# A change to a kernel

A Trainium2 kernel in raw Bass. Each change is traced through the code before it is run; then its result is given, and at the end why.

## The inputs

From the reference program:

~~~python
D_MODEL = 1024
BATCH = 1
SEQ = 512
DEPTH = 1
RET_HEADS = 4
RET_DK = 64
RET_DV = 128
RET_CHUNK = 128
DSA_HEADS = 8
DSA_KV_HEADS = 2
DSA_HD = 64
IDX_HEADS = 8
IDX_HD = 64
TOPK_MAX = 256
Q_BLOCK = 128
N_EXPERTS = 32
TOP_K = 4
D_EXPERT = D_MODEL
SWIGLU_LIMIT = 7.0
SWIGLU_ALPHA = 1.702
MOE_BLOCK = 128
EPS = 1e-6
RET_W = RET_HEADS * RET_DV
DSA_W = DSA_HEADS * DSA_HD
MIX_W = RET_W + DSA_W
IN_SPLITS = (RET_HEADS * RET_DK,
             RET_HEADS * RET_DK,
             RET_W,
             RET_W,
             DSA_HEADS * DSA_HD,
             DSA_KV_HEADS * DSA_HD,
             DSA_KV_HEADS * DSA_HD,
             IDX_HEADS * IDX_HD,
             IDX_HD,
             IDX_HEADS)
IN_COLS = sum(IN_SPLITS)
kernel_name = 'hybrid_retention_dsa_moe_layer'
_drawn_inputs = setup_inputs
def setup_inputs(seed: int = 0) -> dict:
    key = jax.random.key(seed)
    ks = jax.random.split(key, 16)
    f32 = jnp.float32
    def nrm(k, shape, scale):
        return jax.random.normal(k, shape, f32) * scale
    return {
        'x': nrm(ks[0], (BATCH, SEQ, D_MODEL), 1.0),
        'c': nrm(ks[1], (BATCH, D_MODEL), 1.0),
        'ada_w': nrm(ks[2], (DEPTH, D_MODEL, 6 * D_MODEL), 0.5 * D_MODEL ** -0.5),
        'ada_b': nrm(ks[3], (DEPTH, 6 * D_MODEL), 0.02),
        'norm1_g': 1.0 + nrm(ks[4], (DEPTH, D_MODEL), 0.02),
        'w_in': nrm(ks[5], (DEPTH, D_MODEL, IN_COLS), D_MODEL ** -0.5),
        'mix_scale': 1.0 + nrm(ks[6], (DEPTH, MIX_W), 0.02),
        'w_o': nrm(ks[7], (DEPTH, MIX_W, D_MODEL), MIX_W ** -0.5),
        'norm2_g': 1.0 + nrm(ks[8], (DEPTH, D_MODEL), 0.02),
        'router_w': nrm(ks[9], (DEPTH, D_MODEL, N_EXPERTS), D_MODEL ** -0.5),
        'router_b': nrm(ks[10], (DEPTH, N_EXPERTS), 0.01),
        'w_gu': nrm(ks[11], (DEPTH, N_EXPERTS, D_MODEL, 2 * D_EXPERT), D_MODEL ** -0.5),
        'b_gu': nrm(ks[12], (DEPTH, N_EXPERTS, 2 * D_EXPERT), 0.01),
        'w_down': nrm(ks[13], (DEPTH, N_EXPERTS, D_EXPERT, D_MODEL), D_EXPERT ** -0.5),
        'b_down': nrm(ks[14], (DEPTH, N_EXPERTS, D_MODEL), 0.01),
        'final_g': 1.0 + nrm(ks[15], (D_MODEL,), 0.02),
    }
def setup_inputs(seed=0):
    import zlib
    import numpy as np
    out = dict(_drawn_inputs(seed))
    spreads = {}
    factors = {'norm1_g': 3.105,
     'mix_scale': 6.937,
     'norm2_g': 11.527,
     'router_b': 21.462,
     'b_gu': 43.538,
     'b_down': 180.167,
     'final_g': 22.802}
    for name, (base, spread) in spreads.items():
        noise = np.random.default_rng([zlib.crc32(name.encode()), seed]).standard_normal(out[name].shape)
        drawn = base * np.exp(spread * noise) if base else spread * noise
        out[name] = __import__('jax').numpy.asarray(drawn.astype(out[name].dtype))
    for name, factor in factors.items():
        out[name] = (out[name] * factor).astype(out[name].dtype)
    return out
~~~

## The kernel

This version passes the check below. Parts that the changes do not touch are left out, as marked.

~~~python
import math
from contextlib import ExitStack
import numpy as np
import concourse.bass as bass
from concourse import mybir
ALU = mybir.AluOpType
ACT = mybir.ActivationFunctionType
AX = mybir.AxisListType
F32 = mybir.dt.float32
F32R = mybir.dt.float32r
BF16 = mybir.dt.bfloat16
I32 = mybir.dt.int32
U32 = mybir.dt.uint32
P = 128
D = 1024
S = 512
T = S // P
KD = D // P
EPS = 1e-6
RH, RDV = 4, 128
AH, AG, HD = 8, 2, 64
# ... lines 22 to 24 left out
K = 4
# ... lines 26 to 36 left out
SLOT = 2048
SLOTS = 6
SEQUENCE = "A" * 8 + "WWWBBBWBWBBW" + "BWBBW" * 2 + "BBWBWB" + "OOOO"
LOAD_A, LOAD_W, LOAD_B, LOAD_O = [[n for n, m in enumerate(SEQUENCE) if m == which] for which in "AWBO"]
# ... lines 41 to 46 left out
A_VEC = 0
A_HT = A_VEC + 1
# ... lines 49 to 53 left out
A_AK = A_SC + 3 * IH
A_AV = A_AK + 1
A_AQ = A_AV + 1
# ... lines 57 to 74 stand in the diff
RET_FROM = 5
SPLIT_EVERY = 3
H_DVE = 5
def build(nc, x, c, ada_w, ada_b, norm1_g, w_in, mix_scale, w_o, norm2_g, router_w, router_b,
# ... lines 79 to 83 left out
    xn2_dram = nc.dram_tensor("xn2_rows", (S, D), F32, kind="Internal").ap()
    g_dram = nc.dram_tensor("g_rows", (2, D), F32, kind="Internal").ap()
    y_dram = nc.dram_tensor("expert_rows", (S * K, D), F32, kind="Internal").ap()
    ctx = ExitStack()
    with ctx:
        def sb(name, shape, dt=F32):
            return ctx.enter_context(nc.sbuf_tensor(name, shape, dt))
        def sem(name):
            return ctx.enter_context(nc.semaphore(name))
        banks = ctx.enter_context(nc.psum_tensor("bank", [P, 4096], F32))
        bank = [banks[:, 512 * i:512 * i + 512] for i in range(8)]
        ring = sb("ring", [P, SLOTS * SLOT])
        xs = sb("xs", [P, T, D])
        AREA = 18440
        area = sb("area", [P, AREA])
        area_at = nc.sbuf_base - 4 * AREA
        def view(at, *dims):
            n = int(np.prod(dims))
            assert at + n <= AREA, (at, dims)
            v = area[:, at:at + n]
            if len(dims) == 2:
                v = v.rearrange("p (a b) -> p a b", a=dims[0])
            if len(dims) == 3:
                v = v.rearrange("p (a b c) -> p a b c", a=dims[0], b=dims[1])
            return v
        iqT = view(0, 4, S)
        rqT, rkT = view(0, 2, S), view(1024, 2, S)
        ikT = view(2048, S)
        akT = view(2560, S)
# ... lines 113 to 125 stand in the diff
        pr = view(9760, 4, 2, S)
        NEG_AT = [0, 128, 384, 768]
        neg = view(13856, 1280)
        rel = view(15136, 3, S)
# ... lines 130 to 132 left out
        decay = view(15136, RH, S)
        sq = view(17184, 512)
        g_row = view(17408, D)
# ... lines 136 to 153 left out
        ident = sb("ident", [P, P])
        ones = sb("ones", [P, P])
# ... lines 156 to 158 left out
        after = dist[:, P:2 * P]
# ... lines 160 to 165 left out
        vecT = sb("vecT", [P, 72])
        cs = sb("cs", [P, KD])
        csig = sb("csig", [P, KD])
        sc_c = sb("sc_c", [P, KD])
        modA = sb("modA", [P, 16])
        modB = sb("modB", [P, 16])
        a1 = sb("a1", [P, KD])
        a2 = sb("a2", [P, KD])
# ... lines 174 to 201 left out
        e_hi = sb("e_hi", [P, PARTS, SLOT], F32R)
        e_lo_at = [nc.sbuf_base, nc.sbuf_base + 4 * SLOT, area_at, area_at + 4 * SLOT]
        e_lo = [nc.alloc_sbuf_tensor_at(f"e_lo{n}", [P, SLOT], F32R, offset=at) for n, at in enumerate(e_lo_at)]
        act_hi = nc.alloc_sbuf_tensor_at("act_hi", [P, KD, P], F32R, offset=area_at + 4 * 5632)
        act_lo = nc.alloc_sbuf_tensor_at("act_lo", [P, KD, P], F32R, offset=area_at + 4 * 6656)
        with ExitStack() as first:
            h_lo = first.enter_context(nc.sbuf_tensor("h_lo", [P, KD, S], F32R))
            h_hi = first.enter_context(nc.sbuf_tensor("h_hi", [P, KD, S], F32R))
        ring_more = sb("ring_more", [P, 2 * SLOT])
        with ExitStack() as second:
            hT = second.enter_context(nc.sbuf_tensor("hT", [P, KD, S], F32))
# ... lines 213 to 219 stand in the diff
        hot32 = routes[:, 1024:1152].rearrange("p (t e) -> p t e", e=E)
        tabT = routes[:, 1280:1408]
# ... lines 222 to 227 left out
        landed = [sem(f"landed{i}") for i in range(SLOTS)]
        raw_in = [sem(f"raw_in{i}") for i in range(SLOTS)]
# ... lines 230 to 236 stand in the diff
        dve_full, dve_taken = sem("dve_full"), sem("dve_taken")
        dve_step, act_step, pool_step = sem("dve_step"), sem("act_step"), sem("pool_step")
# ... lines 239 to 242 left out
        mod_full = sem("mod_full")
        affine_ready = sem("affine_ready")
        rel_added, rgsig_ready = sem("rel_added"), sem("rgsig_ready")
        decay_raw, decay_ready = sem("decay_raw"), sem("decay_ready")
        g_bias_in, g_stored = sem("g_bias_in"), sem("g_stored")
# ... lines 248 to 278 left out
        def slot(n):
            s = n % SLOTS
            return ring[:, s * SLOT:(s + 1) * SLOT]
# ... lines 282 to 303 left out
        def abank(j):
            return bank[j % 3]
        def hbank(k):
            return bank[1 + k % 7]
        def dbank(j):
            return bank[3] if j == D_RG + T - 1 else bank[4 + j % 3]
        class Opening:
            def __init__(self, i):
                self.i, self.n0 = i, CHUNKS * i
            def at(self, c):
# ... lines 314 to 316 left out
            def landed(self, c):
                s = self.raw_slot(c)
                return raw_in[s], 16 * ((self.n0 + c + 4) // SLOTS + (1 if s >= 4 else 0))
        class Later:
            def __init__(self, i):
                self.i = i
            def at(self, c):
# ... lines 324 to 326 left out
            def landed(self, c):
# ... lines 328 to 336 left out
        def _(sp):
            sp.dma_start(cs[:], c.rearrange("o (p k) -> p (o k)", p=P)).then_inc(small_in, 16)
            sp.dma_start(vec_in[0:48, :], ada_b.rearrange("o (j p) -> (o j) p", p=P)).then_inc(small_in, 16)
            sp.dma_start(vec_in[48:56, :], norm1_g.rearrange("o (j p) -> (o j) p", p=P)).then_inc(small_in, 16)
            sp.dma_start(vec_in[56:64, :], norm2_g.rearrange("o (j p) -> (o j) p", p=P)).then_inc(small_in, 16)
            sp.dma_start(vec_in[64:72, :], mix_scale.rearrange("o (j p) -> (o j) p", p=P)).then_inc(small_in, 16)
            for t in range(T):
                sp.dma_start(xs[:, t, :], x[t * P:(t + 1) * P, :]).then_inc(x_in[t], 16)
            def load(n, dst, src):
                sp.dma_start(dst, src).then_inc(landed[n % SLOTS], 16)
# ... lines 347 to 349 left out
            WIN_COLS = [None, 2304, 2560, 2048, None, None, 0, 256, 1024, 1280, 512, 768]
            def slot_free(n):
                which = SEQUENCE[n]
# ... lines 353 to 360 stand in the diff
                if i == 0:
                    d = wcols(n, 136)
                    sp.dma_start(d[:, :, 0:64], win[:, :, 2816:2880]).then_inc(key_in, 16)
                    sp.dma_start(d[:, :, 64:128], win[:, :, 2816:2880]).then_inc(key_in, 16)
                    load(n, d[:, :, 128:136], win[:, :, 2880:2888])
                elif i in (4, 5):
                    d = wcols(n)
                    for a in range(2):
                        for b in range(2):
                            at = 1536 + PAIRS[2 * (i - 4) + a][b] * HD
                            q = sp.dma_start(d[:, :, (2 * a + b) * HD:(2 * a + b + 1) * HD],
                                             win[:, :, at:at + HD])
                            if (a, b) == (1, 1):
                                q.then_inc(landed[n % SLOTS], 16)
                            else:
                                q.then_inc(query_in[i - 4], 16)
                else:
                    at = WIN_COLS[i]
                    load(n, wcols(n), win[:, :, at:at + 256])
            for n, which in enumerate(SEQUENCE):
                if n >= SLOTS:
                    slot_free(n - SLOTS)
                if which == "A":
                    k = LOAD_A.index(n)
                    load(n, slot(n), ada[:, k, 0:2048])
# ... lines 386 to 392 stand in the diff
                    load(n, slot(n).rearrange("p (k n) -> p k n", k=2), wo[:, 2 * i:2 * i + 2, :])
            def gu_chunk(period, c, e):
                s = period.raw_slot(c)
                sp.dma_start(raw(s), w_gu[e, c * P:(c + 1) * P, :]).then_inc(raw_in[s], 16)
            def down_chunk(period, c, q, e):
                s = period.raw_slot(c)
                src = w_down[e, 2 * q * P:(2 * q + 2) * P, :].rearrange("(p k) n -> p k n", k=2)
                sp.dma_start(raw(s).rearrange("p (k n) -> p k n", k=2), src).then_inc(raw_in[s], 16)
            def raw_free(period, c):
                sp.wait_ge(lo_ready, period.at(c) - (SLOTS - 1))
            def opening(i, e):
                period = Opening(i)
                for c in range(GU):
# ... lines 406 to 412 stand in the diff
                        sp.wait_ge(dve_full, D_["o31"] + 1)
                    gu_chunk(period, c, e)
# ... lines 415 to 431 left out
            sp.wait_ge(tables_ready, 1)
# ... lines 433 to 442 left out
            sp.wait_ge(all_scattered, 1)
# ... lines 444 to 447 left out
            for n in range(2 * T):
                t, cols = n // 2, half_cols(n)
                sp.wait_ge(out_ready, n + 1)
                sp.dma_start(out[t * P:(t + 1) * P, cols], xs[:, t, cols]).then_inc(out_done, 16)
            sp.wait_ge(out_done, 16 * 2 * T)
        @block.gpsimd
        def _(pool):
            steps = [0]
            def done(ins):
                steps[0] += 1
                ins.then_inc(pool_step, 1)
                pool.wait_ge(pool_step, steps[0])
# ... lines 460 to 462 left out
            done(nc.gpsimd.affine_select(out=ident[:], in_=ones[:], compare_op=ALU.is_equal, fill=0.0, base=0,
# ... lines 464 to 466 left out
            done(nc.gpsimd.iota(dist[:], pattern=[[1, S]], base=-384, channel_multiplier=-1,
                                allow_small_or_imprecise_dtypes=True))
            done(nc.gpsimd.iota(tok4[:], pattern=[[P * K, T], [1, K]], base=1, channel_multiplier=K,
                                allow_small_or_imprecise_dtypes=True))
            for b in range(4):
# ... lines 472 to 494 stand in the diff
            for h in range(RH):
                pool.wait_ge(decay_raw, 2 + h)
                nc.gpsimd.affine_select(out=decay[:, h, 0:P], in_=decay[:, h, 0:P], compare_op=ALU.is_ge, fill=0.0,
                                        base=0, pattern=[[1, P]], channel_multiplier=-1).then_inc(decay_ready, 1)
            done(nc.gpsimd.affine_select(out=after, in_=ones[:], compare_op=ALU.is_gt, fill=0.0, base=0,
# ... lines 500 to 502 left out
            done(nc.gpsimd.memset(q_mod, 0.0))
            for off in (-64, -32, 0, 32, 64, 96):
# ... lines 505 to 513 stand in the diff
            pool.wait_ge(values_taken, 4)
            pool.dma_start(rw, router_w.rearrange("(k p) e -> p k e", p=P)).then_inc(router_in, 16)
            pool.dma_start(rb[:], router_b[0].partition_broadcast(P)).then_inc(router_in, 16)
# ... lines 517 to 520 left out
            pool.dma_start(g2_row, g_dram[1].partition_broadcast(P)).then_inc(last_rows_in, 16)
            pool.dma_start(fg_row, final_g.partition_broadcast(P)).then_inc(last_rows_in, 16)
# ... lines 523 to 532 left out
            def choose_bias(sel, at, ready):
                pool.tensor_copy(sel[:], hot96[:, at].broadcast_to((96, P))).then_inc(ready, 1)
# ... lines 535 to 592 left out
        def _(a):
            steps = [0]
            def done(ins):
                steps[0] += 1
                ins.then_inc(act_step, 1)
                a.wait_ge(act_step, steps[0])
            def copy(dst, src, scale=1.0):
                return nc.scalar.activation(dst, src, ACT.Copy, scale=scale)
# ... lines 601 to 603 left out
            nc.scalar.activation(csig[:], cs[:], ACT.Sigmoid).then_inc(csig_ready, 1)
# ... lines 605 to 608 left out
            copy(nmax[:, 0, 0:1], ident[:, 0:1]).then_inc(y_ready, 1)
            nc.scalar.activation(rt[:, 0:T], ss[:, 0:T], ACT.Sqrt, scale=1.0 / D, bias=epsc[:]).then_inc(rms_root, 1)
            a.wait_ge(rms_inv, 1)
            for t in range(T):
                copy(xn[:, t, :], xs[:, t, :], ri[:, t:t + 1]).then_inc(xn_ready, 1)
# ... lines 614 to 630 stand in the diff
                    if h // 2 in (4, 5):
                        a.wait_ge(query_in[h // 2 - 4], 48)
                if h >= AHEAD:
                    a.wait_ge(*half_done(h - AHEAD))
                copy(split_half(w_hi, h), w_half(h)).then_inc(w_hi_ready, 1)
            w_hi_part(0)
            w_hi_part(1)
            a.wait_ge(affine_ready, 1)
            for k in range(KD):
                j = A_HT + k
                a.wait_ge(act_full, j + 1)
                if k < H_DVE:
                    affine(h_hi[:, k, :], hbank(k)[:], a1[:, k:k + 1], modA[:, k:k + 1]).then_inc(act_taken, 1)
                else:
                    affine(h_whole[k], hbank(k)[:], a1[:, k:k + 1], modA[:, k:k + 1]).then_inc(act_taken, 1)
                    a.wait_ge(act_taken, j + 1)
                    copy(h_hi[:, k, :], h_whole[k]).then_inc(h_hi_ready, 1)
            for h in range(2, AHEAD):
                w_hi_part(h)
            def take(j, dst, scale=1.0, src=None):
                a.wait_ge(act_full, j + 1)
                copy(dst, abank(j)[:] if src is None else src, scale).then_inc(act_taken, 1)
# ... lines 653 to 660 left out
            for n in range(3 * IH):
                t = 1 + n // IH
                a.wait_ge(act_full, A_SC + n + 1)
                if n >= 3:
                    a.wait_ge(rel_added, n - 2)
                nc.scalar.activation(rel[:, n % 3, 0:(t + 1) * P], abank(A_SC + n)[:, 0:(t + 1) * P],
                                     ACT.Relu).then_inc(act_taken, 1)
            take(A_AK, akT)
            w_hi_part(10)
            take(A_AV, avT)
            w_hi_part(11)
            for m in range(4):
                if m == 0:
                    a.wait_ge(scales_ready, AH)
                take(QUERY[m], aqT[:, m, :], q_scale[:, m:m + 1])
                w_hi_part(12 + m)
                if m == 0:
                    take(A_VT, av, 1.0, abank(A_VT)[:].rearrange("p (t n) -> p t n", t=T))
# ... lines 679 to 690 stand in the diff
                    a.wait_ge(dve_taken, D_RG + t - 1)
                nc.scalar.activation(rel[:, t % 2, :], dbank(D_RG + t)[:], ACT.Sigmoid).then_inc(rgsig_ready, 1)
            a.wait_ge(rel_added, 3 * IH)
            sigmoid_rg(0)
            sigmoid_rg(1)
# ... lines 696 to 701 stand in the diff
            for h in range(RH):
                nc.scalar.activation(decay[:, h, :], decay[:, RH - 1, :], ACT.Exp,
                                     scale=LOG_G[h]).then_inc(decay_raw, 1)
            for h in range(RH):
                b = bank[3 + 4 * (h % 2)]
                a.wait_ge(ro_full, h + 1)
                for n in range(T):
# ... lines 709 to 714 stand in the diff
                    a.wait_ge(logits_taken, 2 * i + b + 1)
                    p = pr[:, i % 4, b, 0:w]
                    nc.scalar.activation(p, p, ACT.Exp, scale=-1.0, bias=nmax[:, i % 4, b:b + 1],
                                         accum_out=psum_[:, i % 4, b:b + 1]).then_inc(prob_ready, 1)
            def turned(i):
                q, t = divmod(i, T)
# ... lines 721 to 723 left out
                copy(prT[:, 2 * (q % 2), 0:t + 1, t * P:(t + 1) * P],
                     bank[4][:, 0:(t + 1) * P].rearrange("p (m n) -> p m n", n=P)).then_inc(turned_even, 1)
            def values_out(half):
                a.wait_ge(values_full, 2 * half + 2)
                for n in range(2):
                    k = 4 + 2 * n + half
                    copy(hT[:, k, :], bank[6 + n][:], vecT[:, 64 + k:65 + k]).then_inc(values_taken, 1)
            def retention_out(k):
                j = A_MIX + k
                a.wait_ge(act_full, j + 1)
                copy(hT[:, k, :], abank(j)[:], vecT[:, 64 + k:65 + k]).then_inc(act_taken, 1)
# ... lines 735 to 747 left out
            def normal(t):
# ... lines 749 to 753 left out
                copy(xn2[:, t, :], xs[:, t, :], ri[:, t:t + 1]).then_inc(xn2_ready, 1)
            def h2(t):
                for half in range(2):
                    j = A_H2 + 2 * t + half
                    a.wait_ge(act_full, j + 1)
# ... lines 759 to 851 left out
        def _(pe):
            def free(j):
                if j >= 3:
                    pe.wait_ge(act_taken, j - 2)
            def dfree(j):
                if j >= 3 and j != D_RG + T - 1:
                    pe.wait_ge(dve_taken, j - 2)
            def have(n):
                pe.wait_ge(landed[n % SLOTS], 16 * (n // SLOTS + 1))
# ... lines 861 to 874 stand in the diff
                    mm = pe.transpose(hbank(k)[:, t * P:(t + 1) * P], xn[:, t, k * P:(k + 1) * P], ident[:])
                mm.then_inc(act_full, 1)
            def exact(o, left_hi, left_lo, right_hi, right_lo, first, last):
                pe.matmul(o, left_hi, right_hi, start=first, stop=False)
# ... lines 879 to 884 stand in the diff
                for k in range(KD):
                    if h == 0:
                        pe.wait_ge(h_lo_ready, k + 1)
                    mm = exact(abank(j)[0:width, :], wh[:, k, :], wl[:, k, :], h_hi[:, k, :], h_lo[:, k, :],
                               k == 0, k == KD - 1)
                mm.then_inc(act_full, 1)
# ... lines 891 to 895 left out
            pe.wait_ge(act_taken, A_IW + 1)
            for t in range(T):
                mm = pe.transpose(abank(A_IT)[:, t * IH:(t + 1) * IH], iwT[:, t * P:(t + 1) * P], ident[0:IH, 0:IH])
            mm.then_inc(act_full, 1)
            pe.wait_ge(act_taken, A_IQ + 4)
            for n in range(3 * IH):
# ... lines 902 to 905 left out
                pe.matmul(abank(j)[:, 0:(t + 1) * P], iqT[lo:lo + HD, h // 2, t * P:(t + 1) * P],
                          ikT[lo:lo + HD, 0:(t + 1) * P], start=True, stop=True).then_inc(act_full, 1)
# ... lines 908 to 910 left out
            free(A_VT)
            pe.wait_ge(act_taken, A_AV + 1)
            for t in range(T):
                mm = pe.transpose(abank(A_VT)[:, t * P:(t + 1) * P], avT[:, t * P:(t + 1) * P], ident[:])
            mm.then_inc(act_full, 1)
            for m in range(1, 4):
                by_feature(QUERY[m], 8 + m)
            for m in range(2):
# ... lines 919 to 924 stand in the diff
                    kk = slice(k * P, (k + 1) * P)
                    mm = exact(o.rearrange("p (s n) -> p s n", s=2), h_hi[:, k, rows], h_lo[:, k, rows],
# ... lines 927 to 932 stand in the diff
                    if c == 1:
                        mm.then_inc(dve_full, 1)
# ... lines 935 to 956 stand in the diff
                for m in range(T):
                    j = D_RS + h * T + m
                    dfree(j)
                    pe.matmul(dbank(j)[:, 0:RS_W[m]], rkT[lo:lo + HD, h // 2, m * P:(m + 1) * P],
                              rqT[lo:lo + HD, h // 2, m * P:S], start=True, stop=True).then_inc(dve_full, 1)
                b = bank[3 + 4 * (h % 2)]
# ... lines 963 to 969 stand in the diff
                        at = RS_AT[m] + (n - m) * P
                        mm = pe.matmul(b[:, n * P:(n + 1) * P], rs[:, h % 2, at:at + P],
                                       rv[:, m, h * P:(h + 1) * P], start=(m == 0), stop=(m == n))
                mm.then_inc(ro_full, 1)
            def logits(i):
                q, t = divmod(i, T)
# ... lines 976 to 992 left out
            def values(q):
# ... lines 994 to 997 left out
                for m in range(T):
                    for b, h in enumerate(PAIRS[q]):
                        at = HD * (h % 2)
# ... lines 1001 to 1003 left out
            def turn_retention(k):
# ... lines 1005 to 1008 left out
                mm.then_inc(act_full, 1)
            pe.wait_ge(act_taken, A_RV + 2 * T)
            pe.wait_ge(ro_taken, RH)
            pe.wait_ge(dve_taken, D_RS + T * RH)
# ... lines 1013 to 1039 left out
            def turn_rows(t):
                pe.wait_ge(xn2_ready, t + 1)
                for half in range(2):
                    j = A_H2 + 2 * t + half
                    free(j)
                    for q in range(4):
                        at = (4 * half + q) * P
# ... lines 1047 to 1136 left out
            def down(period, c0):
# ... lines 1138 to 1145 left out
                for n in range(DN):
                    c = c0 + n
                    pe.wait_ge(lo_ready, period.at(c) + 1)
                    for k in range(2):
                        kk = 2 * n + k
# ... lines 1151 to 1209 left out
        def _(v):
            steps = [0]
            def done(ins):
                steps[0] += 1
                ins.then_inc(dve_step, 1)
# ... lines 1215 to 1250 stand in the diff
            for k in range(KD):
                if k < H_DVE:
                    v.wait_ge(act_taken, A_HT + k + 1)
                    ts(h_whole[k], hbank(k)[:], a1[:, k:k + 1], modA[:, k:k + 1], ALU.mult,
                       ALU.add).then_inc(h_copied, 1)
# ... lines 1256 to 1258 left out
                tt(h_lo[:, k, :], h_whole[k], h_hi[:, k, :].bitcast(F32), ALU.subtract).then_inc(h_lo_ready, 1)
            for h in range(2, 10):
                w_lo_part(h)
            for n in range(3 * IH):
# ... lines 1263 to 1265 left out
                v.wait_ge(act_taken, A_SC + n + 1)
                stt(out=o, in0=rel[:, n % 3, 0:w], scalar=iw[:, t, h:h + 1],
                    in1=future[:, S - w:S] if h == 0 else o, op0=ALU.mult, op1=ALU.add).then_inc(rel_added, 1)
                v.wait_ge(rel_added, n + 1)
            def lo(period, c):
                v.wait_ge(hi_ready, period.at(c) + 1)
                tt(e_lo[c % PARTS][:], raw(period.raw_slot(c)), e_hi[:, c % PARTS, :].bitcast(F32),
                   ALU.subtract).then_inc(lo_ready, 1)
            def x_rest(i):
                for half in range(2):
                    v.wait_ge(xhi_ready, i * 2 + (half + 1))
                    at = slice(4 * half, 4 * half + 4)
                    tt(x_lo[:, at, :], xgT[:, at, :], x_hi[:, at, :].bitcast(F32), ALU.subtract).then_inc(xlo_ready, 1)
            def act_rest(i):
                for half in range(2):
                    v.wait_ge(ahi_ready, i * 2 + (half - 1))
                    at = slice(4 * half, 4 * half + 4)
                    tt(act_lo[:, at, :], bank[6 + half].rearrange("p (k n) -> p k n", k=4),
                       act_hi[:, at, :].bitcast(F32), ALU.subtract).then_inc(alo_ready, 1)
            for t in range(1, T):
                w = (t + 1) * P
                o = score[:, SC_AT[t]:SC_AT[t] + w]
                for r in range(N_SEL // 8):
                    h, rest = divmod((t - 1) * (N_SEL // 8) + r, SPLIT_EVERY)
                    if rest == 1 and h + 10 < W_HALVES:
                        w_lo_part(h + 10)
                    cur = o if r == 0 else work[:, 0:w]
                    done(nc.vector.max(mx8[:], cur))
# ... lines 1294 to 1315 stand in the diff
                    v.wait_ge(ro_full, h - 1)
                for m in range(T):
                    j = D_RS + h * T + m
                    v.wait_ge(dve_full, j + 1)
                    tt(rs[:, h % 2, RS_AT[m]:RS_AT[m] + RS_W[m]], dbank(j)[:, 0:RS_W[m]],
                       decay[:, h, 0:RS_W[m]], ALU.mult).then_inc(dve_taken, 1)
            def biased(i):
                q, t = divmod(i, T)
# ... lines 1324 to 1333 left out
            def normalised(i):
# ... lines 1335 to 1338 left out
                for b in range(2):
                    p = pr[:, i % 4, b, 0:w]
                    ts(p, p, pinv[:, i % 4, b:b + 1], None, ALU.mult).then_inc(norm_ready, 1)
            def turned(i):
                q, t = divmod(i, T)
                v.wait_ge(turned_full, 2 * i + 2)
                if q >= 2:
                    v.wait_ge(values_full, q - 1)
# ... lines 1347 to 1352 stand in the diff
                    biased(i)
                if i == RET_FROM:
                    v.wait_ge(ro_summed, 1)
                    done(nc.vector.reciprocal(ri[:], rt[:]))
                for r in range(2 * (i - RET_FROM), 2 * (i - RET_FROM) + 2):
                    if 0 <= r < T * RH:
                        o = rgs[:, r // RH, (r % RH) * P:(r % RH + 1) * P]
                        stt(out=o, in0=ro[:, r // RH, r % RH, :], scalar=ri[:, r:r + 1], in1=o,
                            op0=ALU.mult, op1=ALU.mult).then_inc(ret_ready, 1)
# ... lines 1362 to 1366 left out
            def residual(t, q):
                j = D_[f"o{t}{q}"]
                o = xs[:, t, q * 512:(q + 1) * 512]
                v.wait_ge(dve_full, j + 1)
                tt(tmp, dbank(j)[:], g_row[:, q * 512:(q + 1) * 512], ALU.mult).then_inc(dve_taken, 1)
                v.wait_ge(dve_taken, j + 1)
                tt(o, o, tmp, ALU.add).then_inc(x2_ready, 1)
# ... lines 1374 to 1377 left out
            def choose(t):
                j = D_[f"l{t}"]
                v.wait_ge(dve_full, j + 1)
                tt(lgt[:, t, :], dbank(j)[:, 0:E], rb[:], ALU.add).then_inc(dve_taken, 1)
                v.wait_ge(dve_taken, j + 1)
# ... lines 1383 to 1388 left out
                nc.vector.tensor_reduce(hot32[:, t, :], o.rearrange("p k e -> p e k"), AX.X,
                                        ALU.add).then_inc(hot_ready, 1)
            def place(t):
                c4 = slice(t * K, (t + 1) * K)
                j = D_[f"c{t}"]
                v.wait_ge(dve_full, j + 1)
# ... lines 1395 to 1408 left out
                at = (t % 2) * K
# ... lines 1410 to 1567 left out
~~~

## The check

Each version is built for the chip and then run in the instruction-level simulator with its race detector on. The run must end, and the outputs must be finite and agree with the reference within bounds. A version can fail by a data race, a semaphore race, a deadlock, NaN or inf, wrong values, a read of memory that it has not written, or a refusal by the build. The simulator fills memory that was never written with NaN and refuses most reads of bytes that still belong to an earlier tile. The race detector takes semaphore waits and drains, with what follows from them, as order. Queue order serves between TensorE's matmuls and transposes, except in the row-tile case below; on another engine it does not order a compute instruction's write after an earlier compute instruction's read, whatever the distance. It also counts as data races, when nothing orders them, two engines on one PSUM bank and 32-partition quadrant, reads included; two matmuls from different row tiles of one tiling mode into one bank and quadrant; and two Pool instructions in which different Q7 cores both read or both write the same 16 partitions, the cores being counted from each operand's start partition. A wait on an engine's compute instruction covers its earlier compute instructions. Most reads of SBUF or PSUM bytes last written under another tensor's name are refused, padding included.

## Change 1, to the kernel above

~~~diff
--- before.py
+++ after.py
@@ -57,18 +57,18 @@
 A_VT = A_AQ + 1
 A_RQ = A_VT + 4
 A_RK = A_RQ + 2
-A_RV = A_RK + 2
-A_MIX = A_RV + 2 * T
+A_M0 = A_RK + 2
+A_RV = A_M0 + 1
+A_M1 = A_RV + 2 * T
+A_MIX = A_M1 + 1
 A_H2 = A_MIX + RH
 D_RG = 0
-D_GROW = D_RG + T
-D_RS = D_GROW + 4
+D_RS = D_RG + T
 D_WO = D_RS + T * RH
 AFTER_MIX = [f"o{t}{q}" for t in range(T - 1) for q in range(2)] + ["l0", "o30", "c0", "l1", "o31"]
 AFTER_MIX += ["c1", "l2", "l3", "c2", "c3"]
 D_ = {name: D_WO + n for n, name in enumerate(AFTER_MIX)}
 W_HALVES = 24
-B_POOL = [n for n in range(2 * KD) if n % 2 or n >= 12]
 PAIRS = [(q, 4 + (q ^ 1)) for q in range(4)]
 STEPS = 4 * T
 TURN_LAG, VALUE_LAG = 3, 5
@@ -113,13 +113,13 @@
         aqT = view(3072, 4, S)
         rv = view(5120, T, 512)
         rgs = view(7168, T, 512)
+        g_bias, mrow, g_vals = view(9760, S), view(12320, 2, S), view(13344, S)
         av = view(9216, T, 128)
         iw = view(9728, T, IH)
         iwT = view(16672, S)[0:IH, :]
         avT = view(7168, S)
         xn = view(3072, T, D)
         h_whole = [view(0 if k < 4 else 7168, 4, S)[:, k % 4, :] for k in range(KD)]
-        acc = view(9760, 4096)
         RS_W = [S - P * m for m in range(T)]
         RS_AT = [sum(RS_W[:m]) for m in range(T)]
         rs = view(9760, 2, sum(RS_W))
@@ -213,7 +213,6 @@
             ro = hT[:, 0:4, :].rearrange("p t (h e) -> p t h e", h=RH)
         x_hi = sb("x_hi", [P, KD, P], F32R)
         x_lo = sb("x_lo", [P, KD, P], F32R)
-        g_vals, g_bias = ring[0:1, 4 * SLOT:5 * SLOT], ring[0:1, 5 * SLOT:6 * SLOT]
         routes = sb("routes", [P, 1736])
         hot = routes[:, 0:512].rearrange("p (n e) -> p n e", e=E)
         hotC = routes[:, 512:640].rearrange("p (n e) -> p n e", e=E)
@@ -230,7 +229,8 @@
         hi_ready, lo_ready, chunk_used = sem("hi_ready"), sem("lo_ready"), sem("chunk_used")
         xhi_ready, xlo_ready = sem("xhi_ready"), sem("xlo_ready")
         ada_used = sem("ada_used")
-        rest_scaled, rest_used = sem("rest_scaled"), [sem("rest_used_even"), sem("rest_used_odd")]
+        silu_ready, rest_used, mrow_ready = sem("silu_ready"), sem("rest_used"), sem("mrow_ready")
+        g_ready = sem("g_ready")
         w_hi_ready, w_lo_ready, rg_half = sem("w_hi_ready"), sem("w_lo_ready"), sem("rg_half")
         wo_used = sem("wo_used")
         act_full, act_taken = sem("act_full"), sem("act_taken")
@@ -353,8 +353,7 @@
                 if which == "A":
                     sp.wait_ge(ada_used, LOAD_A.index(n) + 1)
                 elif which == "B":
-                    k, half = divmod(LOAD_B.index(n), 2)
-                    sp.wait_ge(rest_used[half], k + 1)
+                    sp.wait_ge(rest_used, LOAD_B.index(n) + 1)
                 elif which == "W":
                     sp.wait_ge(w_lo_ready, 2 * LOAD_W.index(n) + 2)
             def w_in_load(i, n):
@@ -386,7 +385,7 @@
                 elif which == "W":
                     w_in_load(LOAD_W.index(n), n)
                 elif which == "B":
-                    k, half = divmod(LOAD_B.index(n), 2)
+                    half, k = divmod(LOAD_B.index(n), KD)
                     load(n, slot(n), ada[:, k, 2048 * (half + 1):2048 * (half + 2)])
                 else:
                     i = LOAD_O.index(n)
@@ -406,7 +405,7 @@
                     if i > 0 or c >= SLOTS:
                         raw_free(period, c)
                     elif c == 0:
-                        sp.wait_ge(g_stored, 16)
+                        sp.wait_ge(rest_used, 2 * KD)
                     elif 2 <= c < 5:
                         sp.wait_ge(wo_used, c - 1)
                     elif c == 5:
@@ -472,23 +471,15 @@
                 done(nc.gpsimd.iota(eid[32 * b:32 * b + 32, :], pattern=[[0, 1]], base=0, channel_multiplier=1,
                                     allow_small_or_imprecise_dtypes=True))
             nc.gpsimd.memset(flag[0:32, :], 0.0).then_inc(consts_ready, 1)
-            done(nc.gpsimd.memset(acc[:, 2048:4096], 0.0))
             for m, pair in enumerate(PAIRS):
                 for b, h in enumerate(pair):
                     nc.gpsimd.memset(q_scale[HD * b:HD * b + HD, m:m + 1],
                                      HD ** -0.5 / SLOPE[h]).then_inc(scales_ready, 1)
                     pool.wait_ge(scales_ready, 2 * m + b + 1)
-            for i, n in enumerate(B_POOL):
-                k, half = n // 2, n % 2
-                o = acc[:, 2048 * half:2048 * half + 2048]
-                pool.wait_ge(rest_scaled, i + 1)
-                if k > 0:
-                    pool.wait_ge(rest_used[half], k)
-                nc.gpsimd.tensor_tensor(o, slot(LOAD_B[n]), o, ALU.add).then_inc(rest_used[half], 1)
-            pool.wait_ge(rest_used[0], KD)
-            pool.wait_ge(rest_used[1], KD)
-            pool.dma_start(g_bias[:, 0:D], ada_b[0:1, 2 * D:3 * D]).then_inc(g_bias_in, 16)
-            pool.dma_start(g_bias[:, D:2 * D], ada_b[0:1, 5 * D:6 * D]).then_inc(g_bias_in, 16)
+            for g in range(4):
+                at = (2 * D, 2 * D + 512, 5 * D, 5 * D + 512)[g]
+                pool.dma_start(g_bias[32 * g:32 * g + 32, :],
+                               ada_b[0, at:at + 512].partition_broadcast(32)).then_inc(g_bias_in, 16)
             pool.wait_ge(dve_taken, D_RG + T)
             nc.gpsimd.iota(decay[:, RH - 1, :], pattern=[[1, S]], base=0, channel_multiplier=-1,
                            allow_small_or_imprecise_dtypes=True).then_inc(decay_raw, 1)
@@ -505,9 +496,11 @@
                 done(nc.gpsimd.affine_select(out=q_mod, in_=q_mod, compare_op=ALU.not_equal, fill=1.0,
                                              base=off, pattern=[[1, 96]], channel_multiplier=-1))
             nc.gpsimd.memset(flag[0:32, :], 0.0).then_inc(late_consts, 1)
-            pool.wait_ge(dve_taken, D_GROW + 4)
-            pool.dma_start(g_dram.rearrange("(o a) d -> o (a d)", o=1), g_vals).then_inc(g_stored, 16)
-            pool.wait_ge(g_stored, 16)
+            pool.wait_ge(g_ready, 2)
+            for g in range(4):
+                pool.dma_start(g_dram[g // 2:g // 2 + 1, (g % 2) * 512:(g % 2) * 512 + 512],
+                               g_vals[32 * g:32 * g + 1, :]).then_inc(g_stored, 16)
+            pool.wait_ge(g_stored, 64)
             pool.wait_ge(ro_taken, RH)
             pool.dma_start(g_row, g_dram[0].partition_broadcast(P)).then_inc(g1_in, 16)
             pool.wait_ge(act_taken, A_MIX + RH)
@@ -614,17 +607,9 @@
             j = A_VEC
             a.wait_ge(act_full, j + 1)
             copy(vecT[:], abank(j)[:, 0:72]).then_inc(act_taken, 1)
-            def rest_scale(low, high):
-                for n in B_POOL:
-                    k, r = n // 2, LOAD_B[n]
-                    if low < r < high:
-                        a.wait_ge(landed[r % SLOTS], 16 * (r // SLOTS + 1))
-                        copy(slot(r), slot(r), sc_c[:, k:k + 1]).then_inc(rest_scaled, 1)
             def w_hi_part(h):
                 n = LOAD_W[h // 2]
                 if h % 2 == 0:
-                    if h > 0:
-                        rest_scale(LOAD_W[h // 2 - 1], n)
                     a.wait_ge(landed[n % SLOTS], 16 * (n // SLOTS + 1))
                     if h == 0:
                         a.wait_ge(key_in, 32)
@@ -679,12 +664,20 @@
             for m in range(2):
                 take(A_RQ + m, rqT[:, m, :])
                 w_hi_part(16 + m)
+            def rows_out_of_bank(half):
+                a.wait_ge(rest_used, KD * (half + 1))
+                copy(mrow[:, half, :], bank[7][:]).then_inc(mrow_ready, 1)
+            def turned_rows(half):
+                j = (A_M0, A_M1)[half]
+                src = abank(j).rearrange("p (j g r) -> p g j r", j=4, r=32)[:, 2 - 2 * half:4 - 2 * half, :, 0]
+                take(j, modB[:, 8 * half:8 * half + 8].rearrange("p (g j) -> p g j", g=2), 1.0, src)
+            rows_out_of_bank(0)
             for m in range(2):
                 take(A_RK + m, rkT[:, m, :], HD ** -0.5)
                 w_hi_part(18 + m)
+            turned_rows(0)
             for h in range(20, W_HALVES):
                 w_hi_part(h)
-            rest_scale(LOAD_W[-1], len(SEQUENCE))
             def sigmoid_rg(t):
                 a.wait_ge(dve_full, D_RG + t + 1)
                 if t >= 2:
@@ -696,6 +689,7 @@
             for c in range(2):
                 for t in range(T):
                     take(A_RV + c * T + t, rv[:, t, 256 * c:256 * c + 256], 1.0, abank(A_RV + c * T + t)[:, 0:256])
+            rows_out_of_bank(1)
             sigmoid_rg(2)
             sigmoid_rg(3)
             a.wait_ge(decay_raw, 1)
@@ -709,6 +703,8 @@
                     done(nc.scalar.activation(sq[:, 0:P], b[:, n * P:(n + 1) * P], ACT.Square,
                                               accum_out=ss[:, n * RH + h:n * RH + h + 1]))
                 copy(ro[:, :, h, :], b[:].rearrange("p (t e) -> p t e", t=T)).then_inc(ro_taken, 1)
+                if h == 0:
+                    turned_rows(1)
             def probs(i):
                 w = (i % T + 1) * P
                 for b in range(2):
@@ -861,14 +857,38 @@
             pe.wait_ge(consts_ready, 1)
             pe.wait_ge(small_in, 16 * 5)
             pe.transpose(abank(A_VEC)[:, 0:72], vec_in, ident[0:72, 0:72]).then_inc(act_full, 1)
+            def mod_rows(b, n, k, used):
+                have(n)
+                for g in range(4):
+                    mm = pe.matmul(b[32 * g:32 * g + 32, :], sc_c[:, k:k + 1].broadcast_to((P, 32)),
+                                   slot(n)[:, 512 * g:512 * g + 512], start=(k == 0), stop=(k == KD - 1))
+                mm.then_inc(used, 1)
+                return mm
+            def rest_rows(low, high):
+                for i, n in enumerate(LOAD_B):
+                    if low < n < high:
+                        if i == KD:
+                            pe.wait_ge(mrow_ready, 2)
+                        mod_rows(bank[7], n, i % KD, rest_used)
+            def rest_turned(half):
+                j = (A_M0, A_M1)[half]
+                pe.wait_ge(mrow_ready, 2 + half)
+                free(j)
+                for q in range(4):
+                    mm = pe.transpose(abank(j)[:, q * P:(q + 1) * P], mrow[:, half, q * P:(q + 1) * P], ident[:])
+                mm.then_inc(act_full, 1)
+            pe.wait_ge(act_taken, A_VEC + 1)
+            pe.wait_ge(silu_ready, 1)
+            for k in range(KD // 2):
+                mod_rows(bank[0], LOAD_A[k], k, ada_used)
             pe.wait_ge(xn_ready, T)
             for k in range(KD):
                 if k == KD - 1:
-                    pe.wait_ge(act_taken, A_VEC + 1)
-                    pe.wait_ge(ada_used, KD)
-                    for m in range(16):
-                        mm = pe.matmul(bank[0][:, m:m + 1], acc[:, m * P:(m + 1) * P], ones[:, 0:1], start=True,
-                                       stop=True)
+                    for kk in range(KD // 2, KD):
+                        mod_rows(bank[0], LOAD_A[kk], kk, ada_used)
+                    pe.wait_ge(mrow_ready, 1)
+                    for q in range(4):
+                        mm = pe.transpose(bank[0][:, q * P:(q + 1) * P], mrow[:, 0, q * P:(q + 1) * P], ident[:])
                     mm.then_inc(mod_full, 1)
                     pe.wait_ge(h_copied, 1)
                 for t in range(T):
@@ -879,6 +899,8 @@
                 pe.matmul(o, left_hi, right_lo, start=False, stop=False)
                 return pe.matmul(o, left_lo, right_hi, start=False, stop=last)
             def by_feature(j, h, width=P):
+                if h % 2 == 0 and h > 0:
+                    rest_rows(LOAD_W[h // 2 - 1], LOAD_W[h // 2])
                 pe.wait_ge(w_lo_ready, h + 1)
                 free(j)
                 wh, wl = split_half(w_hi, h), split_half(w_lo, h)
@@ -919,6 +941,7 @@
                 by_feature(A_RQ + m, 12 + m)
             for m in range(2):
                 by_feature(A_RK + m, 14 + m)
+            rest_turned(0)
             def by_token(o, h, t):
                 pair, rows = slice(h % AHEAD, h % AHEAD + 2), slice(t * P, (t + 1) * P)
                 for k in range(KD):
@@ -927,6 +950,7 @@
                                w_hi[:, pair, kk], w_lo[:, pair, kk], k == 0, k == KD - 1)
                 return mm
             for c in range(2):
+                rest_rows(LOAD_W[7 + c], LOAD_W[8 + c])
                 pe.wait_ge(w_lo_ready, 16 + 2 * c + 2)
                 for t in range(T):
                     mm = by_token(dbank(D_RG + t)[:, 256 * c:256 * c + 256], 16 + 2 * c, t)
@@ -935,22 +959,13 @@
                 if c == 0:
                     mm.then_inc(rg_half, 1)
             for c in range(2):
+                rest_rows(LOAD_W[9 + c], LOAD_W[10 + c])
                 pe.wait_ge(w_lo_ready, 20 + 2 * c + 2)
                 for t in range(T):
                     j = A_RV + c * T + t
                     free(j)
                     by_token(abank(j)[:, 0:256], 20 + 2 * c, t).then_inc(act_full, 1)
-            pe.wait_ge(rest_used[0], KD)
-            pe.wait_ge(rest_used[1], KD)
-            for m in range(16):
-                mm = pe.matmul(bank[7][:, m:m + 1], acc[:, 1024 + m * P:1024 + (m + 1) * P], ones[:, 0:1],
-                               start=True, stop=True)
-            mm.then_inc(mod_full, 1)
-            for n, at in enumerate((0, 512, 3072, 3584)):
-                j = D_GROW + n
-                dfree(j)
-                pe.matmul(dbank(j)[0:1, :], ones[:, 0:1], acc[:, at:at + 512], start=True,
-                          stop=True).then_inc(dve_full, 1)
+            rest_rows(LOAD_W[-1], len(SEQUENCE))
             pe.wait_ge(act_taken, A_RV + 2 * T)
             for h in range(RH):
                 lo = HD * (h % 2)
@@ -963,7 +978,7 @@
                 if h >= 2:
                     pe.wait_ge(ro_taken, h - 1)
                 elif h == 1:
-                    pe.wait_ge(affine_ready, 2)
+                    rest_turned(1)
                 pe.wait_ge(dve_taken, D_RS + h * T + T)
                 for n in range(T):
                     for m in range(n + 1):
@@ -1215,36 +1230,22 @@
                 v.wait_ge(dve_step, steps[0])
             tt, ts, stt = nc.vector.tensor_tensor, nc.vector.tensor_scalar, nc.vector.scalar_tensor_tensor
             v.wait_ge(csig_ready, 1)
-            done(tt(sc_c[:], cs[:], csig[:], ALU.mult))
+            tt(sc_c[:], cs[:], csig[:], ALU.mult).then_inc(silu_ready, 1)
             v.wait_ge(rms_root, 1)
             nc.vector.reciprocal(ri[:, 0:T], rt[:, 0:T]).then_inc(rms_inv, 1)
-            def modulate(n, at, k, used):
-                v.wait_ge(landed[n % SLOTS], 16 * (n // SLOTS + 1))
-                o = acc[:, at:at + 2048]
-                if k == 0:
-                    ins = ts(o, slot(n), sc_c[:, k:k + 1], None, ALU.mult)
-                else:
-                    ins = stt(out=o, in0=slot(n), scalar=sc_c[:, k:k + 1], in1=o, op0=ALU.mult, op1=ALU.add)
-                ins.then_inc(used, 1)
-            def rest_sum(low, high):
-                for k in range(KD):
-                    if low < LOAD_B[2 * k] < high and 2 * k not in B_POOL:
-                        modulate(LOAD_B[2 * k], 0, k, rest_used[0])
-                        v.wait_ge(rest_used[0], k + 1)
             def w_lo_part(h):
-                if h % 2 == 0 and h > 0:
-                    rest_sum(LOAD_W[h // 2 - 1], LOAD_W[h // 2])
                 v.wait_ge(w_hi_ready, h + 1)
                 tt(split_half(w_lo, h), w_half(h), split_half(w_hi, h).bitcast(F32),
                    ALU.subtract).then_inc(w_lo_ready, 1)
-            for k in range(KD):
-                modulate(LOAD_A[k], 0, k, ada_used)
-                v.wait_ge(ada_used, k + 1)
             w_lo_part(0)
             w_lo_part(1)
+            v.wait_ge(ada_used, KD)
+            nc.vector.tensor_copy(mrow[:, 0, :], bank[0][:]).then_inc(mrow_ready, 1)
             v.wait_ge(act_taken, A_VEC + 1)
             v.wait_ge(mod_full, 1)
-            done(tt(modA[:], bank[0][:, 0:16], vecT[:, 0:16], ALU.add))
+            done(tt(modA[:].rearrange("p (g j) -> p g j", g=4),
+                    bank[0].rearrange("p (j g r) -> p g j r", j=4, r=32)[:, :, :, 0],
+                    vecT[:, 0:16].rearrange("p (g j) -> p g j", g=4), ALU.add))
             stt(out=a1[:], in0=modA[:, 8:16], scalar=1.0, in1=vecT[:, 48:56], op0=ALU.add,
                 op1=ALU.mult).then_inc(affine_ready, 1)
             v.wait_ge(affine_ready, 1)
@@ -1294,22 +1295,16 @@
                     done(nc.vector.match_replace(work[:, 0:w], mx8[:], cur, TAKEN))
                 done(ts(work[:, 0:w], work[:, 0:w], -2.0e38, UNSEEN, ALU.is_ge, ALU.mult))
                 done(tt(neg[:, NEG_AT[t]:NEG_AT[t] + w], work[:, 0:w], dist[:, S - w:S], ALU.add))
-            rest_sum(LOAD_W[-1], len(SEQUENCE))
             done(ts(work[:, 0:P], future[:, 384:512], 0.0, UNSEEN, ALU.is_lt, ALU.mult))
             done(tt(neg[:, 0:P], work[:, 0:P], dist[:, 384:512], ALU.add))
             for t in range(T):
                 v.wait_ge(rgsig_ready, t + 1)
                 tt(rgs[:, t, :], dbank(D_RG + t)[:], rel[:, t % 2, :], ALU.mult).then_inc(dve_taken, 1)
-            v.wait_ge(mod_full, 2)
-            done(tt(modB[:], bank[7][:, 0:16], vecT[:, 24:40], ALU.add))
-            stt(out=a2[:], in0=modB[:, 8:16], scalar=1.0, in1=vecT[:, 56:64], op0=ALU.add,
-                op1=ALU.mult).then_inc(affine_ready, 1)
-            v.wait_ge(g_bias_in, 32)
-            for n in range(4):
-                j = D_GROW + n
-                v.wait_ge(dve_full, j + 1)
-                tt(g_vals[:, n * 512:(n + 1) * 512], dbank(j)[0:1, :], g_bias[:, n * 512:(n + 1) * 512],
-                   ALU.add).then_inc(dve_taken, 1)
+            v.wait_ge(g_bias_in, 64)
+            v.wait_ge(mrow_ready, 3)
+            for half in range(2):
+                at = slice(64 * half, 64 * half + 64)
+                tt(g_vals[at, :], mrow[at, half, :], g_bias[at, :], ALU.add).then_inc(g_ready, 1)
             v.wait_ge(decay_ready, RH)
             for h in range(RH):
                 if h >= 2:
@@ -1347,6 +1342,11 @@
                 nc.vector.tensor_copy(prT[:, 2 * (q % 2) + 1, 0:t + 1, t * P:(t + 1) * P],
                                       bank[5][:, 0:(t + 1) * P].rearrange("p (m n) -> p m n",
                                                                           n=P)).then_inc(turned_odd, 1)
+            v.wait_ge(act_taken, A_M1 + 1)
+            done(tt(modB[:], modB[:], vecT[:, 24:40], ALU.add))
+            stt(out=a2[:], in0=modB[:, 8:16], scalar=1.0, in1=vecT[:, 56:64], op0=ALU.add,
+                op1=ALU.mult).then_inc(affine_ready, 1)
+            v.wait_ge(g_stored, 64)
             v.wait_ge(ro_full, RH)
             for i in range(STEPS + TURN_LAG):
                 if i < STEPS:
~~~

### Trace

1. Hunks, in order.
   - Constants: A_M0 and A_M1 are inserted, D_GROW is dropped (D_RS becomes 4, D_WO 20), and B_POOL goes.
   - Views: `g_bias` is 9760..10272, `mrow` 12320..13344, `g_vals` 13344..13856. `acc` and the ring copies of g_vals/g_bias go.
   - Semaphores: silu_ready, a single rest_used, mrow_ready and g_ready.
   - SP: B order becomes half-major, slot_free waits on rest_used, and opening c==0 waits on rest_used 16.
   - Pool: the accumulate loop is replaced by four g_bias DMAs, and there are four g_dram stores.
   - ACT: rest_scale goes; rows_out_of_bank and turned_rows arrive.
   - PE: mod_rows (bank 0, then bank 7), rest_rows and rest_turned.
   - DVE: modulate goes. The mrow copy, the strided modA add, the g_vals adds, a later modB add and a g_stored wait arrive.

2. Do the new matmuls land correctly? `pe.matmul(b[32 * g:32 * g + 32, :], sc_c[:, k:k + 1].broadcast_to((P, 32)), ...)` has K=128 and M=32, and its outputs start at 0/32/64/96. The Trainium skill's TensorE page allows those four column positions. The PSUM page clears bits per bank and quadrant, so each g's `start` at k=0 touches only its own quadrant. All four share one row tile, and N=512 fp32 fills exactly one bank. This closes.

3. Bank 0: A_VEC sits there first; `pe.wait_ge(act_taken, A_VEC + 1)` covers ACT's read. DVE copies the bank after ada_used 8, and PE transposes into it after mrow_ready 1. Column 128j+32g+r holds row g, feature 512g+128j+p. `"p (j g r) -> p g j r"` with r=0 therefore gives modA index 4g+j, which is right.

4. Bank 7: hbank(6) was there. by_feature(h=0) waits for all eight h_lo_ready counts, which follow the ACT read of bank 7. The first B matmuls come later, since n=11 is first met between LOAD_W[2]=10 and LOAD_W[3]=14, at h=6. At B index 8, `pe.wait_ge(mrow_ready, 2)` holds the restart until ACT has copied half 0. At h==1, rest_turned(1) waits for mrow_ready 3 before ro rewrites bank 7. This closes.

5. Can the ring deadlock?
   - W loads are n=8,9,10,14,16,19,21,24,26,29,32,34. B loads are 11,12,13,15,17,18,20,22,23,25,27,28,30,31,33,35.
   - First: n=17 needs B11 freed, which PE does at h=6. n=19 needs B13, the same place, before ACT's w_hi_part(10).
   - Middle: at h=14 PE uses B22 (rest_used 8), then waits for mrow_ready 2. ACT reaches rows_out_of_bank(0) after w_hi_part(16) and (17), which need n=26, hence B20, used at h=12.
   - Late: w_hi_part(20) needs n=32, which needs n=31 issued, hence B25, used before RG c=0. w_hi_part(22) needs n=34, hence B28, used before RG c=1.
   - Last: B35 needs W29's low half.
   - Each of these is met, so no cycle appears.

6. Is mrow_ready a semaphore race? DVE gives 1. ACT's 2 needs rest_used 8, which PE gives only after passing mrow_ready 1. ACT's 3 follows its own 2. The counts are ordered, and so is the rewrite of `mrow[:, 0, :]` after PE's transpose of it.

7. Halves: half 0 is gate1 (g 0,1) and shift2 (g 2,3); half 1 is scale2 and gate2. The slices `2 - 2 * half:4 - 2 * half` pick shift2, then scale2, matching vecT[:, 24:40]. g_vals takes rows 0..63 of half 0 and 64..127 of half 1, and the g_bias offsets agree.

8. Renumbered banks: D_RS=4 gives bank 5, and dfree(4) waits for dve_taken 2, which covers j=1 there. j=6 is bank 4 behind dve_taken 4. D_WO=20 now starts in bank 6, which values used; the deciding waits in the w_o loop are left out. A_M1's bank is read by ACT before ro_taken 2, and PE waits for ro_taken 4 afterwards.

9. Ring slots 4 and 5 for the experts: rest_used 16 follows PE's w_lo_ready 24, so both W34 and B35 are finished with. This closes.

10. Who reuses the new SBUF views? `rs = view(9760, 2, sum(RS_W))` with sum 1280 spans 9760..12320. mrow begins exactly at 12320, so mrow and g_vals miss rs. `g_bias = view(9760, S)` is exactly the bytes of `rs[:, 0, 0:512]`, the output for h=0, m=0, where RS_AT[0]=0 and RS_W[0]=512.

11. Is DVE's read of g_bias ordered before that rs write?
   - The reads are the two `tt(g_vals[at, :], mrow[at, half, :], g_bias[at, :], ALU.add).then_inc(g_ready, 1)`, covering all 128 partitions.
   - The next DVE instruction with a memory effect is `tt(rs[:, h % 2, ...], dbank(j)..., decay...)`. Only `v.wait_ge(decay_ready, RH)` and `v.wait_ge(dve_full, j + 1)` with j=4 stand between; the ro_full wait starts at h=2.
   - decay_ready comes from Pool's four affine_selects, which wait on decay_raw and on dve_taken D_RG+T=4. Pool reaches `pool.wait_ge(g_ready, 2)` only later.
   - ACT's exps behind decay_raw depend on sigmoid waits and decay_raw 1, with no g_ready.
   - dve_full 5 comes from PE's j=4 matmul, behind act_taken A_RV+2T and dfree(4), dve_taken 2. The g_vals adds increment g_ready, not dve_taken.
   - So no chain carries the completion of either read into the write. Queue order on DVE does not order a write after an earlier read under the check. This is a data race on every schedule.

12. Later reuse: pr slots 2 and 3 cover mrow and g_vals, but `v.wait_ge(g_stored, 64)` sits ahead of the steps loop. The stores follow g_ready 2, so that wait covers both the store reads and the adds' reads. It comes after the rs writes and cannot repair step 11.

13. modB: the add follows act_taken A_M1+1, and `done` orders it before a2. PE reaches A_M1 at h==1 after ro_full 1, which releases ACT from h=0, so there is no cycle.

14. Ranking: the certain fault is the write of rs over g_bias with no wait on g_ready, met at the first retention score tile. The bank 6 start of step 8 is only undetermined. The values and semaphore counts otherwise agree, so the forecast is a data race reported in SBUF.

Verdict before the run: it fails with a data race (chance of passing: 8 in 100).

### Result

The version failed with a data race.

~~~text
RaceCondition: Single-core race (core 0)
WRITE(area) without proper synchronization with prior op READ(area) which is DVE instruction #175, but this WRITE is only synchronized with DVE instructions through #174.
Prior Instruction I-4690 : DVE TensorTensor wait:S[mrow_ready]>=3 out=[dt.float32@area_set+13344:[[18440, 64], [1, 512]]] in=[dt.float32@area_set+12320:[[18440, 64], [1, 512]], dt.float32@area_set+9760:[[18440, 64], [1, 512]]] op=AluOpType.add  update:S[g_ready]++1
Current Instruction I-4694 : DVE TensorTensor wait:S[dve_full]>=5 out=[dt.float32@area_set+9760:[[18440, 128], [1, 512]]] in=[dt.float32@bank_set+2560:[[4096, 128], [1, 512]], dt.float32@area_set+15136:[[18440, 128], [1, 512]]] op=AluOpType.mult  update:S[dve_taken]++1
~~~

## Trying a fix

Step 11 found it. Read I-4690 is the half 0 add: mrow at 12320, g_bias at 9760, g_vals at 13344. Write I-4694 is rs for h=0, m=0, also at 9760, behind dve_full 5. DVE must await g_ready 2, which covers both adds.

~~~diff
--- before.py
+++ after.py
@@ -1306,4 +1306,5 @@
                 at = slice(64 * half, 64 * half + 64)
                 tt(g_vals[at, :], mrow[at, half, :], g_bias[at, :], ALU.add).then_inc(g_ready, 1)
+            v.wait_ge(g_ready, 2)
             v.wait_ge(decay_ready, RH)
             for h in range(RH):
~~~

Both adds increment g_ready on DVE itself, so the wait for 2 orders their reads of g_bias before every rs write and cannot block on another engine. No count changes and no space is taken. The remaining risk is a second fault hidden behind the first: the renumbered w_o tiles now start in bank 6, and the waits around values and retention turns in that stretch are left out. Chance of passing: 77 in 100.

The patched version passed the check.

The run confirms that the race is gone and that no second fault hid behind it in the simulator; the patched version was not run on a chip. The patch removes the reported race: the wait covers both `g_vals` adds and keeps the whole change. It gives up only letting DVE go on to its `decay_ready` wait before both adds complete. By the model of held instructions named below, a chip would make the first `rs` product wait for both adds anyway, so there the patch only states an order that the check could not see. The write stood behind `decay_ready` 4 as well as `dve_full` 5, but neither carries the adds. The forecast's doubt about bank 6 rested on left-out lines.

## Why change 1 failed

The rule comes from the check: DVE queue order does not order a write after an earlier read, whatever the distance. Before the change `g_bias` lay in the ring, at `ring[0:1, 5 * SLOT:6 * SLOT]`, so this read shared no bytes with `rs`.

On a chip, the Trainium skill's VectorE page settles it through its model of held instructions. The half-1 add's output starts at partition 64, quadrant 2, and the `rs` output starts in quadrant 0. The product is therefore held until every earlier Vector instruction has finished, so by that model only the checker objects. Not run on a chip.

The trace in hindsight. Steps 10 and 11 decided it, by the real cause. The message names the half-0 read, the first of the two that step 11 listed. Step 8 left the start of `D_WO` in bank 6 open because the output-projection waits are left out; the patched version keeps that numbering and passed, so in the simulator the doubt is settled.

To carry over. When a change moves an operand into a shared scratch area, find the next writer of those bytes, and for the check, when both are compute instructions off TensorE and the writer does not itself read those bytes, as here, require a semaphore wait or a drain that covers the read even when reader and writer share the queue. Where a wait is to serve, check that the writer's waits reach a counter incremented by the reader or, if the reader is a compute instruction, by a later compute instruction of its engine.
